# A change to a kernel

A Trainium2 kernel in raw Bass. Each change is traced through the code before it is run; then its result is given, and at the end why.

## The inputs

From the reference program:

~~~python
D_MODEL = 1024
BATCH = 1
SEQ = 512
DEPTH = 1
DEC_BATCH = 1
DEC_SEQ = 256
PAST_LEN = 128
HEAD_DIM = 64
A_Q_HEADS = 8
A_KV_HEADS = 2
A_GROUP = A_Q_HEADS // A_KV_HEADS
B_WINDOWS = (128, 512, 2048)
B_DILATIONS = (1, 4, 16)
B_N_GROUPS = len(B_WINDOWS)
B_HEADS_PER_GROUP = 4
B_HEADS = B_N_GROUPS * B_HEADS_PER_GROUP
D_FF = 4 * D_MODEL
GRID_W = 64
AXIAL_THETA = 10000.0
PARTIAL_THETA = 500000.0
PARTIAL_ROPE_DIM = HEAD_DIM // 4
Q_BLOCK = 128
EPS = 1e-6
A_Q_W = A_Q_HEADS * HEAD_DIM
A_KV_W = A_KV_HEADS * HEAD_DIM
B_W = B_HEADS * HEAD_DIM
B_OUT_W = B_HEADS_PER_GROUP * HEAD_DIM
IN_SPLITS = (A_Q_W, A_KV_W, A_KV_W, B_W, B_W, B_W, D_MODEL, D_MODEL)
IN_W = sum(IN_SPLITS)
kernel_name = "hybrid_axial_gqa_dilated_encoder"
_drawn_inputs = setup_inputs
def setup_inputs(seed: int = 0) -> dict:
    key = jax.random.key(seed)
    ks = jax.random.split(key, 13)
    f32 = jnp.float32
    def w(k, shape, fan_in):
        return jax.random.normal(k, shape, f32) * (fan_in ** -0.5)
    def gain(k, shape):
        return 1.0 + 0.02 * jax.random.normal(k, shape, f32)
    return {
        "x_prompt": jax.random.normal(ks[0], (BATCH, SEQ, D_MODEL), f32),
        "x_sample": jax.random.normal(ks[1], (DEC_BATCH, DEC_SEQ, D_MODEL), f32),
        "w_in": w(ks[2], (DEPTH, D_MODEL, IN_W), D_MODEL),
        "w_a_out": w(ks[3], (DEPTH, A_Q_W, D_MODEL), A_Q_W),
        "w_b_out": w(ks[4], (DEPTH, B_OUT_W, D_MODEL), B_OUT_W),
        "w_out": w(ks[5], (DEPTH, D_MODEL, D_MODEL), D_MODEL),
        "g_mix": gain(ks[6], (DEPTH, D_MODEL)),
        "q_gain": gain(ks[7], (DEPTH, HEAD_DIM)),
        "k_gain": gain(ks[8], (DEPTH, HEAD_DIM)),
        "g_mlp": gain(ks[9], (DEPTH, D_MODEL)),
        "w_up": w(ks[10], (DEPTH, D_MODEL, D_FF), D_MODEL),
        "w_down": w(ks[11], (DEPTH, D_FF, D_MODEL), D_FF),
        "g_final": gain(ks[12], (D_MODEL,)),
    }
def setup_inputs(seed=0):
    import zlib
    import numpy as np
    out = dict(_drawn_inputs(seed))
    spreads = {}
    factors = {'g_mix': 8.0, 'q_gain': 8.0, 'k_gain': 8.0, 'g_mlp': 9.121, 'g_final': 8.251}
    for name, (base, spread) in spreads.items():
        noise = np.random.default_rng([zlib.crc32(name.encode()), seed]).standard_normal(out[name].shape)
        drawn = base * np.exp(spread * noise) if base else spread * noise
        out[name] = __import__('jax').numpy.asarray(drawn.astype(out[name].dtype))
    for name, factor in factors.items():
        out[name] = (out[name] * factor).astype(out[name].dtype)
    return out
~~~

## The kernel

This version passes the check below. Parts that the changes do not touch are left out, as marked.

~~~python
from contextlib import ExitStack
import numpy as np
import concourse.bass as bass
from concourse import mybir
F32 = mybir.dt.float32
F32R = mybir.dt.float32r
ALU = mybir.AluOpType
ACT = mybir.ActivationFunctionType
AX_X = mybir.AxisListType.X
P = 128
D = 1024
KC = D // P
TILES, PROMPT_TILES = 6, 4
TOK = TILES * P
PROMPT, SAMPLE = 512, 256
HALF = TOK // 2
HD = 64
A_HEADS, A_KV, A_GROUP = 8, 2, 4
B_HEADS, B_GROUPS = 4, 3
FF = 4096
COLS = 512
EPS = 1e-6
SCALE = HD ** -0.5
# ... lines 24 to 29 stand in the diff
STAT_B = TILES * B_HEADS
STATS = STAT_A + B_GROUPS * STAT_B
# ... lines 32 to 63 left out
def make_schedule():
# ... lines 65 to 68 left out
    steps, units, finished, turned, fresh = [], [], set(), set(), []
    state = {"cut": 0, "tick": 0}
    def cuts(limit):
        for _ in range(limit):
            n = state["cut"]
            if n < len(owner) and (n < RING or owner[n - RING] in finished):
                steps.append(("hi", n))
                state["cut"] += 1
    def unit(name, i, count, rate=0, cut=2, between=None):
        need = len(owner) - owner[::-1].index(name)
        cuts(max(0, need - state["cut"]))
        assert state["cut"] >= need
        for j in range(rate - 1):
            steps.append(("part", name, i, sizes[name] * j // rate, sizes[name] * (j + 1) // rate))
            (between or attend)()
        steps.append(("unit", name, i))
        cuts(cut)
        if i == count - 1:
            finished.add(name)
# ... lines 88 to 105 left out
    def attend(count=1):
        for _ in range(count):
            for entry in list(fresh):
                entry[1] += 1
                if entry[1] > 2:
                    turned.add(entry[0])
                    fresh.remove(entry)
            prepare()
            if len(units) == state["tick"] and (branch_a or band or classes):
                new = next_unit()
                if new is None:
                    return
                units.append(new)
                if new[0] != "A":
                    units.append(next_unit())
            i = state["tick"]
            paired = i < len(units) and units[i][0] != "A" and i % 2 == 0
            if paired and units[i - 1][0] != "A":
                steps.append(("scores_pair", i))
            if 0 <= i - 2 < len(units):
                steps.append(("turn_p", i - 2))
            if paired and units[i - 1][0] == "A":
                steps.append(("scores_pair", i))
            if i < len(units):
                steps.append(("scores", i))
            if 0 <= i - 3 < len(units):
                steps.append(("pv", i - 3))
            state["tick"] += 1
    waiting = []
    def turn_next():
        b, t = waiting.pop(0)
        steps.append(("turn_qk", b, t))
        fresh.append([(b, t), 0])
    def rotated_unit(name, t, rate=0):
        unit(name, t, TILES, rate)
# ... lines 141 to 167 stand in the diff
                if waiting:
                    turn_next()
# ... lines 170 to 222 left out
class Plan:
    def __init__(self):
        self.blocks, self.units, self.steps = make_schedule()
        self.chunks = [c for _, chunks in self.blocks for c in chunks]
        self.start, self.index, self.size = {}, {}, {}
# ... lines 228 to 232 left out
        self.unit_no, self.turn_no, self.qk_no = {}, {}, {}
        self.split_no = {}
# ... lines 235 to 245 stand in the diff
            self.landed_total[n % RING] += 16 * len(c)
            self.landed.append(self.landed_total[n % RING])
# ... lines 248 to 254 stand in the diff
    w_up, w_down = w_up[0], w_down[0]
# ... lines 256 to 261 left out
    with ExitStack() as ctx:
        def sb(stack, name, shape, dt=F32):
            return stack.enter_context(nc.sbuf_tensor(name, shape, dt))
        def sem(name):
            return ctx.enter_context(nc.semaphore(name))
        st = ExitStack()
        ring_whole = sb(st, "ring_whole", [P, RING, COLS])
        st.close()
        ring_lo = sb(ctx, "ring_lo", [P, RING, COLS], F32R)
        ring_hi = sb(ctx, "ring_hi", [P, RING, COLS], F32R)
        act_hi = sb(ctx, "act_hi", [P, KC, TOK], F32R)
        act_lo = sb(ctx, "act_lo", [P, KC, TOK], F32R)
        ident = sb(ctx, "ident", [P, P])
# ... lines 275 to 280 left out
        rope_b = sb(ctx, "rope_b", [P, 10, 2, 16])
# ... lines 282 to 300 stand in the diff
        kT_a = sb(st, "kT_a", [P, A_KV, TOK], F32R)
        v_a = sb(st, "v_a", [P, TILES, A_KV * HD])
# ... lines 303 to 318 stand in the diff
        st.close()
        st = ExitStack()
        sb(st, "hold_o", [P, (21504 + 12288) // 4])
        oTa_hi = sb(st, "oTa_hi", [P, 4, TOK], F32R)
# ... lines 323 to 329 stand in the diff
        mixed_1 = sb(st, "mixed_1", [P, 4, TOK])
# ... lines 331 to 335 left out
        st = ExitStack()
# ... lines 337 to 341 left out
        x2 = sb(st, "x2", [P, TILES, D])
        gain_mlp = sb(st, "gain_mlp", [P, D])
        gain_fin = sb(st, "gain_fin", [P, D])
        xn2 = sb(st, "xn2", [P, 2, D])
# ... lines 346 to 356 left out
        def banks(name):
            return [ctx.enter_context(nc.psum_tensor(f"{name}{i}", [P, 512], F32)) for i in range(2)]
        unit_ps, score_ps, turn_ps, out_ps = banks("unit_ps"), banks("score_ps"), banks("turn_ps"), banks("out_ps")
        landed = [sem(f"landed{i}") for i in range(RING)]
        x_landed = [sem(f"x_landed{i}") for i in range(TILES)]
# ... lines 362 to 367 stand in the diff
        lo_cut = sem("lo_cut")
        squares = sem("squares")
        roots = sem("roots")
        xn_ready = sem("xn_ready")
        unit_done = sem("unit_done")
        unit_free = [sem(f"unit_free{i}") for i in range(2)]
        turned = sem("turned")
        turn_hi = sem("turn_hi")
        turn_free = [sem(f"turn_free{i}") for i in range(2)]
        qk_squares = sem("qk_squares")
        q_roots = sem("q_roots")
        k_roots = sem("k_roots")
        tok_ready = sem("tok_ready")
# ... lines 381 to 383 left out
        scored = sem("scored")
# ... lines 385 to 406 left out
        y_ready = sem("y_ready")
# ... lines 408 to 413 left out
        def free_of(sems, n):
            return sems[n % 2], n // 2 + 1
        def wait_bank(eng, sems, n):
            if n >= 2:
                eng.wait_ge(sems[n % 2], n // 2)
        def tokens_of(name, t):
            if name in ("v12", "qk1", "qk2"):
                return slice(t, PROMPT, 4) if t < PROMPT_TILES else slice(PROMPT + t - 4, TOK, 2)
# ... lines 422 to 427 stand in the diff
            kv, first = divmod(segs[0][0], A_GROUP)
            rows = slice(kv * HD, (kv + 1) * HD)
            return qT_a[rows, first:first + len(segs), t * P:(t + 1) * P], rows
        def class_order(branch, t):
# ... lines 432 to 444 stand in the diff
                        sp.dma_start(ring_whole[:, n % RING, at:at + width],
                                     matrices[matrix][row:row + P, col:col + width]).then_inc(landed[n % RING], 16)
# ... lines 447 to 464 stand in the diff
            sp.dma_start(rope_b[:, :, :, :], rope_b_tab).then_inc(tables_in, 16)
            load_chunks(range(2 * KC, N_CHUNKS))
            sp.wait_ge(unit_done, block_end(plan.index["wo0"]))
# ... lines 468 to 502 left out
        def _(pe):
# ... lines 504 to 510 left out
            def unit(name, i, end):
                n = plan.unit_no[("unit", name, i)]
                begin = begun.get(n, 0)
                begun[n] = end
                if begin == 0:
                    wait_bank(pe, unit_free, n)
# ... lines 517 to 524 stand in the diff
                if name == "yb0" and i == 0:
                    for c in range(2):
                        pe.wait_ge(*free_of(turn_free, plan.turn_no[("turn_b", 1, c)]))
                for k in range(begin, end):
                    if i == 0:
                        pe.wait_ge(lo_cut, first_chunk + k + 1)
# ... lines 531 to 537 left out
                    else:
# ... lines 539 to 541 left out
                        cols = slice(h * HALF, (h + 1) * HALF)
# ... lines 543 to 551 stand in the diff
                        pe.wait_ge(*free_of(turn_free, plan.turn_no[("turn_qk", name, tt)]))
# ... lines 553 to 618 left out
            def down(i, w):
# ... lines 620 to 622 left out
                for k in range(4):
# ... lines 624 to 626 left out
                    cols = slice(t * P, (t + 1) * P)
                    last = split_product(unit_ps[w % 2][:, :], (u_hi[:, k, cols], u_lo[:, k, cols]), ring(slot),
                                         k == 0, k == 3)
                last.then_inc(unit_done, 1)
            for s in steps:
                kind = s[0]
                if kind == "unit":
# ... lines 634 to 657 stand in the diff
                elif kind == "scores_pair":
# ... lines 659 to 691 left out
            with pe.Fori(1, MLP_STEPS) as i:
                for v in range(8):
                    up(i, v)
                for w in range(2 * TILES):
# ... lines 696 to 704 stand in the diff
            def cut_mlp(i, c):
                slot = (N_CHUNKS + c) % RING
                act.wait_ge(landed[slot], i * 16 + (plan.landed_total[slot] + 16))
                cut_hi(slot)
            def relu_of(i, v):
                act.wait_ge(scored, i * 8 + (len(units) + v + 1))
                act.activation(relu[:, v % 2, :], score_ps[v % 2][:, 0:HALF], ACT.Relu).then_inc(relu_done, 1)
            def norm(x_ap, junk, n):
                act.activation(junk, x_ap, ACT.Square, accum_out=ssq[:, n % 2:n % 2 + 1]).then_inc(squares, 1)
# ... lines 714 to 782 stand in the diff
                                   turn_ps[n % 2][:, :].rearrange("p (c t) -> p c t", c=4),
                                   ACT.Copy).then_inc(turn_hi, 1)
                elif kind == "turn_qk":
                    n, name, t = plan.turn_no[s], s[1], s[2]
                    act.wait_ge(turned, n + 1)
                    if name in ("qk1", "qk2"):
                        order = class_order(name[2], t)
# ... lines 790 to 902 left out
            for v in range(8):
# ... lines 904 to 910 stand in the diff
                norm(x2[:, t, :], xn2[:, t % 2, :], n)
        @block.vector
        def _(dve):
            chain = [0]
            def link(ins):
# ... lines 916 to 922 stand in the diff
                dve.wait_ge(roots, n + 1)
                link(dve.reciprocal(rms[:, n % 2:n % 2 + 1], rms[:, n % 2:n % 2 + 1]))
                return dve.scalar_tensor_tensor(dst, src, rms[:, n % 2:n % 2 + 1], gain, ALU.mult, ALU.mult)
            def lo_of_turn(hi, lo, src):
                return dve.tensor_tensor(lo, src, hi.bitcast(F32), ALU.subtract)
            def lo_of_half(hi, lo, src):
# ... lines 929 to 941 stand in the diff
                dve.tensor_reduce(sums, qk_sq[:, 0:width].rearrange("p (h d) -> p h d", d=HD), AX_X,
# ... lines 943 to 951 stand in the diff
                                           ALU.mult))
                pairs = buf.rearrange("p (h a x e) -> p h a x e", h=nh, a=2, x=2)
                turned_pairs = rot[:, 0:width].rearrange("p (h a x e) -> p h a x e", h=nh, a=2, x=2)
                sines = sin[:, pos, :].rearrange("p (a x e) -> p a x e", a=2, x=2)
                for x in range(2):
                    last = dve.tensor_tensor(turned_pairs[:, :, :, x, :], pairs[:, :, :, 1 - x, :],
                                             sines[:, :, x, :].unsqueeze(1).broadcast_to([P, nh, 2, 16]), ALU.mult)
# ... lines 959 to 969 stand in the diff
                dve.wait_ge(tok_ready, q)
# ... lines 971 to 1026 left out
            def take_out(u):
# ... lines 1028 to 1038 left out
                else:
                    tiles = ns // 2 if branch in "12" else 1
                    heads = ns // tiles
                    dst = o_b[:, int(branch), t:t + tiles, :].rearrange("p t (s x d) -> p t s x d", x=2, d=HD)
                    dst = dst[:, :, h // 2:h // 2 + heads, h % 2, :]
                    src = out_ps[u % 2][:, 0:ns * HD].rearrange("p (t s d) -> p t s d", t=tiles, s=heads)
                    last = dve.tensor_copy(dst, src)
# ... lines 1046 to 1060 stand in the diff
                        gain = qk_gain[:, j, :].unsqueeze(1).broadcast_to([P, PROMPT_TILES, HD])
                        dve.tensor_tensor(c[:, :, :], rope_raw[:, 0, :, :], gain, ALU.mult)
# ... lines 1063 to 1065 left out
                        for x in range(2):
                            last = dve.tensor_tensor(
                                out[:, :, :, x, :], raw_s[:, :, :, x, :],
# ... lines 1069 to 1075 stand in the diff
                    last = lo_of_turn(act_hi[at], act_lo[at],
                                      turn_ps[n % 2][:, :].rearrange("p (c t) -> p c t", c=4))
                    last.then_inc(turn_free[n % 2], 1)
# ... lines 1079 to 1086 stand in the diff
                    elif name[0] == "y":
# ... lines 1088 to 1094 stand in the diff
                                                     ALU.add, ALU.mult).then_inc(unit_free[n % 2], 1)
                        else:
                            part = mix_part[:, i % 2, :]
                            dve.scalar_tensor_tensor(part, gate[:, c, cols], 1.0, unit_ps[n % 2][:, 0:HALF],
                                                     ALU.add, ALU.mult).then_inc(unit_free[n % 2], 1)
                            dve.wait_ge(*free_of(unit_free, n))
# ... lines 1101 to 1165 left out
                elif kind == "weight":
                    dve.wait_ge(shares, 1)
                    for g, share in enumerate((w_0, w_c[:, :, 0:4], w_c[:, :, 4:8])):
# ... lines 1169 to 1171 left out
                        dve.tensor_tensor(part, part, share.unsqueeze(3).broadcast_to([P, TILES, B_HEADS, HD]),
                                          ALU.mult).then_inc(weighted, 1)
                elif kind == "up":
                    square_up(0, s[1])
                elif kind == "mix_lo" and s[1] >= 4:
                    c = s[1]
                    dve.wait_ge(mix_hi, mix_order.index(c) + 1)
# ... lines 1179 to 1185 stand in the diff
                for v in range(8):
                    square_up(i, v)
# ... lines 1188 to 1199 left out
def shape_tables():
    pos = np.arange(PROMPT)
    row, col = rope_angles(pos // 64, HD // 2, 10000.0), rope_angles(pos % 64, HD // 2, 10000.0)
# ... lines 1203 to 1205 left out
    rows = np.arange(P)
    order = [t * P + rows for t in range(4)] + [4 * rows + r for r in range(4)] + [2 * rows + r for r in range(2)]
# ... lines 1208 to 1216 left out
    mask = np.concatenate([band] + same, 1)
    out = {"rope_a_tab": a, "rope_b_tab": b, "mask_tab": mask, "ident_tab": np.eye(P)}
# ... lines 1219 to 1224 stand in the diff
    from concourse.bass_utils import run_bass_kernel_spmd
# ... lines 1226 to 1232 stand in the diff
    for name, n in (("y_prompt", PROMPT), ("y_sample", SAMPLE)):
        args.append(nc.dram_tensor(name, (1, n, D), F32, kind="ExternalOutput").ap())
# ... lines 1235 to 1237 left out
~~~

## The check

Each version is built for the chip and then run in the instruction-level simulator with its race detector on. The run must end, and the outputs must be finite and agree with the reference within bounds. A version can fail by a data race, a semaphore race, a deadlock, NaN or inf, wrong values, a read of memory that it has not written, or a refusal by the build. The simulator fills memory that was never written with NaN and refuses most reads of bytes that still belong to an earlier tile. The race detector takes semaphore waits and drains, with what follows from them, as order. Queue order serves between TensorE's matmuls and transposes, except in the row-tile case below; on another engine it does not order a compute instruction's write after an earlier compute instruction's read, whatever the distance. It also counts as data races, when nothing orders them, two engines on one PSUM bank and 32-partition quadrant, reads included; two matmuls from different row tiles of one tiling mode into one bank and quadrant; and two Pool instructions in which different Q7 cores both read or both write the same 16 partitions, the cores being counted from each operand's start partition. A wait on an engine's compute instruction covers its earlier compute instructions. Most reads of SBUF or PSUM bytes last written under another tensor's name are refused, padding included.

## Change 1, to the kernel above

~~~diff
--- before.py
+++ after.py
@@ -24,6 +24,7 @@
 RING = 16
 MLP_STEPS = FF // COLS
 NEG = -1.0e30
+TOK_BUFS = 5
 Q_A, K_A, V_A, Q_B, K_B, V_B, G_A, G_B = 0, 512, 640, 768, 1536, 2304, 3072, 4096
 GW = B_HEADS * HD
 STAT_A = TILES * A_HEADS
@@ -141,27 +142,33 @@
         waiting.append((name, t))
         while len(waiting) > 2:
             turn_next()
-    steps.append(("norm", 0))
-    cuts(2)
-    steps += [("turn", 0, 0), ("turn", 0, 1), ("norm", 1)]
-    cuts(3)
-    steps += [("part", "qa", 0, 0, 3), ("turn", 1, 0), ("turn", 1, 1)]
-    cuts(1)
-    steps += [("part", "qa", 0, 3, 4), ("part", "qa", 1, 0, 4), ("tables",), ("norm", 2)]
-    for k in range(4, KC - 1):
+    for k in range(KC):
+        steps.append(("x_turned", k, 0))
         cuts(1)
-        steps += [("part", "qa", t, k, k + 1) for t in range(2)]
-        if k == 5:
-            steps.append(("norm", 3))
-    steps += [("turn", 2, 0), ("turn", 2, 1), ("norm", 4), ("turn", 3, 0), ("turn", 3, 1)]
-    rotated_unit("qa", 0)
-    rotated_unit("qa", 1)
-    steps += [("part", "qa", 2, 0, 4), ("turn", 4, 0), ("turn", 4, 1), ("norm", 5)]
-    rotated_unit("qa", 2)
-    steps += [("part", "qa", 3, 0, 4), ("turn", 5, 0), ("turn", 5, 1)]
-    for t in range(3, TILES):
-        rotated_unit("qa", t)
-    for name, rate in (("kva", 3), ("qk0", 3), ("v12", 3), ("qk1", 3), ("qk2", 3)):
+        steps += [("x_turned", k, 1), ("qa_pass", k)]
+    finished.add("qa")
+    steps.append(("tables",))
+    for j in range(KC):
+        cuts(1)
+        if j < TILES:
+            steps.append(("norm", j))
+    steps.append(("roots",))
+    def take_qa(t):
+        steps.append(("take_qa", t))
+        waiting.append(("qa", t))
+    take_qa(0)
+    take_qa(1)
+    for t in range(TILES):
+        unit("kva", t, TILES, 3)
+        if t == 1:
+            steps += [("turn_r", 0), ("turn_r", 1)]
+        waiting.append(("kva", t))
+        if t + 2 < TILES:
+            take_qa(t + 2)
+        while len(waiting) > 3:
+            turn_next()
+        attend(1)
+    for name, rate in (("qk0", 3), ("v12", 3), ("qk1", 3), ("qk2", 3)):
         for t in range(TILES):
             if name == "v12":
                 unit(name, t, TILES, rate)
@@ -235,11 +242,11 @@
         for s in self.steps:
             if s[0] == "unit":
                 self.unit_no[s] = len(self.unit_no)
-            elif s[0] in ("turn", "turn_qk", "turn_p", "turn_a", "turn_b", "turn2"):
+            elif s[0] in ("turn_qk", "turn_r", "turn_p", "turn_a", "turn_b", "turn2"):
                 self.turn_no[s] = len(self.turn_no)
                 if s[0] == "turn_qk":
                     self.qk_no[s] = len(self.qk_no)
-                elif s[0] != "turn_p":
+                elif s[0] not in ("turn_p", "turn_r"):
                     self.split_no[s] = len(self.split_no)
         self.landed, self.landed_total = [], [0] * RING
         for n, c in enumerate(self.chunks):
@@ -248,7 +255,7 @@
 def stat_col(branch, t, h):
     return t * A_HEADS + h if branch == "A" else STAT_A + int(branch) * STAT_B + t * B_HEADS + h
 def build(nc, x_prompt, x_sample, w_in, w_a_out, w_b_out, w_out, g_mix, q_gain, k_gain, g_mlp, w_up,
-          w_down, g_final, rope_a_tab, rope_b_tab, mask_tab, ident_tab, y_prompt, y_sample):
+          w_down, g_final, rope_a_tab, rope_b_tab, mask_tab, ident_tab, x_turned, g_turned, y_prompt, y_sample):
     plan = Plan()
     blocks, units, steps = plan.blocks, plan.units, plan.steps
     matrices = {"w_in": w_in[0], "w_a_out": w_a_out[0], "w_b_out": w_b_out[0], "w_out": w_out[0]}
@@ -282,19 +289,23 @@
         neg_max = sb(ctx, "neg_max", [P, STATS])
         den = sb(ctx, "den", [P, STATS])
         eps = sb(ctx, "eps", [P, 1])
+        x_ssq = sb(ctx, "x_ssq", [P, TILES])
+        x_ms = sb(ctx, "x_ms", [P, TILES])
+        x_eps = sb(ctx, "x_eps", [P, TILES])
+        x_rms = sb(ctx, "x_rms", [P, TILES])
+        x_rms_c = sb(ctx, "x_rms_c", [P, TILES])
+        x_rms_row = sb(ctx, "x_rms_row", [P, TOK])
+        g_col = sb(ctx, "g_col", [P, KC])
         ssq = sb(ctx, "ssq", [P, 2])
         rms = sb(ctx, "rms", [P, 2])
         k_ssq = sb(ctx, "k_ssq", [P, A_KV])
         k_rms = sb(ctx, "k_rms", [P, A_KV])
         q_scale = sb(ctx, "q_scale", [P, STAT_A])
-        eps_q = sb(ctx, "eps_q", [P, 1])
         qk_sq = sb(ctx, "qk_sq", [P, 512])
         q_hi = sb(ctx, "q_hi", [P, 2, 2, P], F32R)
         q_lo = sb(ctx, "q_lo", [P, 2, 2, P], F32R)
         st = ExitStack()
-        x_in = sb(st, "x_in", [P, TILES, D])
-        gain_bc = sb(st, "gain_bc", [P, D])
-        xn = sb(st, "xn", [P, 2, D])
+        xT = sb(st, "xT", [P, KC, TOK])
         st.close()
         st = ExitStack()
         qT_a = sb(st, "qT_a", [P, 4, TOK])
@@ -303,16 +314,20 @@
         o_a = sb(st, "o_a", [P, TILES, A_HEADS * HD])
         probs = sb(st, "probs", [P, 2, 512])
         probsT = sb(st, "probsT", [P, 2, 512])
-        tok = sb(st, "tok", [P, 2, 512])
+        tok = sb(st, "tok", [P, TOK_BUFS, 512])
         rot = sb(st, "rot", [P, 512])
         qkT_c = sb(st, "qkT_c", [P, 4, 512])
         v_b = sb(st, "v_b", [P, TILES, B_GROUPS * GW])
         qkT_0 = sb(st, "qkT_0", [P, 4, TOK])
         st.close()
         st = ExitStack()
-        sb(st, "hold_r", [P, 52224 // 4])
+        sb(st, "hold_r", [P, 24576 // 4])
         rope_raw = sb(st, "rope_raw", [P, 2, PROMPT_TILES, HD])
         qk_gain = sb(st, "qk_gain", [P, 2, HD])
+        st.close()
+        st = ExitStack()
+        sb(st, "hold_n", [P, (41984 + TOK_BUFS * 2048 + 2048) // 4])
+        x_in = sb(st, "x_in", [P, TILES, D])
         st.close()
         st = ExitStack()
         o_b = sb(st, "o_b", [P, B_GROUPS, TILES, GW])
@@ -323,7 +338,7 @@
         oTa_lo = sb(st, "oTa_lo", [P, 4, TOK], F32R)
         oTb_hi = sb(st, "oTb_hi", [P, 2, TOK], F32R)
         oTb_lo = sb(st, "oTb_lo", [P, 2, TOK], F32R)
-        sb(st, "hold_g", [P, 4096 // 4])
+        sb(st, "hold_g", [P, 4096 // 4 + (TOK_BUFS - 2) * 512])
         gate = sb(st, "gate", [P, 4, TOK])
         st.close()
         st = ExitStack()
@@ -362,6 +377,18 @@
         ident_in = sem("ident_in")
         tables_in = sem("tables_in")
         gain_in = sem("gain_in")
+        xT_landed = [sem(f"xT_landed{k}") for k in range(KC)]
+        x_hi = sem("x_hi")
+        x_lo = sem("x_lo")
+        x_squares = sem("x_squares")
+        x_means = sem("x_means")
+        x_sqrt = sem("x_sqrt")
+        x_roots = sem("x_roots")
+        rms_spread = sem("rms_spread")
+        qa_done = sem("qa_done")
+        qa_free = sem("qa_free")
+        gate_ready = sem("gate_ready")
+        q_sums = sem("q_sums")
         rope_in = sem("rope_in")
         mlp_gains_in = sem("mlp_gains_in")
         hi_cut = sem("hi_cut")
@@ -422,6 +449,8 @@
             return slice(t * P, (t + 1) * P)
         def block_end(b):
             name = blocks[b][0]
+            if name == "qa":
+                return 0
             return plan.unit_no[("unit", name, 7 if name[0] in "gy" else TILES - 1)] + 1
         def queries(u):
             _, t, segs = units[u]
@@ -432,13 +461,21 @@
             return (int(branch) - 1) * TILES + t
         def class_buffer(branch, t):
             return class_order(branch, t) % 4
+        band_end = max(u for u, unit in enumerate(units) if unit[0] == "0") + 1
+        qa_banks = unit_ps + score_ps + out_ps
+        def piece(k, half):
+            return slice(None), k, slice(half * HALF, (half + 1) * HALF)
+        def gate_no(name, i):
+            return ["ga0", "gb0", "gb1", "ga1"].index(name) * 8 + i
         mix_order = [s[1] for s in steps if s[0] == "mix_hi"]
         block = ctx.enter_context(nc.Block())
         @block.sync
         def _(sp):
             def load_chunks(ns):
                 for n in ns:
-                    if n >= RING:
+                    if RING <= n < RING + KC:
+                        sp.wait_ge(qa_done, TILES)
+                    elif n >= RING:
                         sp.wait_ge(unit_done, block_end(plan.owner[n - RING]))
                     at = 0
                     for matrix, row, col, width in plan.chunks[n]:
@@ -447,18 +484,22 @@
                         at += width
             def load_x(t):
                 sp.dma_start(x_in[:, t, :], x_rows(t)).then_inc(x_landed[t], 16)
-            load_x(0)
-            sp.dma_start(gain_bc[:, :], g_mix[0].partition_broadcast(P)).then_inc(gain_in, 16)
+            def load_xT(k):
+                for half in range(2):
+                    sp.dma_start(xT[piece(k, half)], x_turned[k, :, half * HALF:(half + 1) * HALF])\
+                      .then_inc(xT_landed[k], 16)
+            load_xT(0)
+            for k in range(1, KC):
+                load_xT(k)
+                load_chunks([k])
             sp.dma_start(ident[:, :], ident_tab).then_inc(ident_in, 16)
-            load_chunks((0, 1))
-            load_x(1)
-            load_chunks(range(2, KC))
             sp.dma_start(rope_raw[:, :, :, :], rope_a_tab).then_inc(rope_in, 16)
             sp.dma_start(qk_gain[:, 0, :], q_gain[0].partition_broadcast(P)).then_inc(rope_in, 16)
             sp.dma_start(qk_gain[:, 1, :], k_gain[0].partition_broadcast(P)).then_inc(rope_in, 16)
-            for t in range(2, TILES):
-                load_x(t)
-            load_chunks(range(KC, 2 * KC))
+            for j in range(KC):
+                load_chunks([KC + j])
+                if j < TILES:
+                    load_x(j)
             sp.dma_start(band_mask[:, :], mask_tab[:, 0:3 * P]).then_inc(tables_in, 16)
             sp.dma_start(class_mask[:, :, :],
                          mask_tab[:, 3 * P:].rearrange("p (m c) -> p m c", m=3)).then_inc(tables_in, 16)
@@ -517,8 +558,8 @@
                 out = unit_ps[n % 2]
                 first_chunk, size = plan.start[name], plan.size[name]
                 token_major = name[:2] not in ("ga", "gb", "ya", "yb")
-                if name == "qa" and begin == 0:
-                    pe.wait_ge(*free_of(turn_free, plan.turn_no[("turn", i, 1)]))
+                if name == "kva" and i < 2 and begin == 0:
+                    pe.wait_ge(qa_free, i + 1)
                 if name == "ya0" and i == 0:
                     for t in (TILES - 2, TILES - 1):
                         pe.wait_ge(*free_of(turn_free, plan.turn_no[("turn_a", t)]))
@@ -543,9 +584,27 @@
                         last = split_product(out[:, 0:HALF], ring(slot, slice(c * P, (c + 1) * P)),
                                              (hi[:, k, cols], lo[:, k, cols]), k == 0, k == size - 1)
                 return last
+            def qa_pass(k):
+                for p in range(3):
+                    if p == 0:
+                        pe.wait_ge(hi_cut, k + 1)
+                    if p == 2:
+                        pe.wait_ge(lo_cut, k + 1)
+                    for t in range(TILES):
+                        if p < 2 and t % 3 == 0:
+                            pe.wait_ge((x_hi, x_lo)[p], 2 * k + t // 3 + 1)
+                        tokens = slice(t * P, (t + 1) * P)
+                        sta = (act_lo if p == 1 else act_hi)[:, k, tokens]
+                        mov = (ring_lo if p == 2 else ring_hi)[:, k, :]
+                        last = pe.matmul(qa_banks[t][:, :], sta, mov, start=(k == 0 and p == 0),
+                                         stop=(k == KC - 1 and p == 2))
+                        if k == KC - 1 and p == 2:
+                            last.then_inc(qa_done, 1)
             def scores_a(u):
                 _, t, segs = units[u]
                 bank = score_ps[u % 2]
+                if u == 0:
+                    pe.wait_ge(qa_free, TILES)
                 pe.wait_ge(queries_split, u + 1)
                 for name in ("qa", "kva"):
                     for tt in {t} | {seg[1] + seg[2] - 1 for seg in segs}:
@@ -634,24 +693,33 @@
                     unit(s[1], s[2], plan.size[s[1]]).then_inc(unit_done, 1)
                 elif kind == "part":
                     unit(s[1], s[2], s[4])
-                elif kind in ("turn", "turn2"):
+                elif kind == "qa_pass":
+                    qa_pass(s[1])
+                elif kind == "turn_r":
+                    n, j = plan.turn_no[s], s[1]
+                    pe.wait_ge(x_roots, 1)
+                    wait_bank(pe, turn_free, n)
+                    for c, t in enumerate(range(4) if j == 0 else range(4, TILES)):
+                        last = pe.matmul(turn_ps[n % 2][:, c * P:(c + 1) * P], x_rms[:, t:t + 1].broadcast_to([P, P]),
+                                         ident[:, :], start=True, stop=True)
+                    last.then_inc(turned, 1)
+                elif kind == "turn2":
                     n, t, half = plan.turn_no[s], s[1], s[2]
-                    if n == 0:
-                        pe.wait_ge(ident_in, 16)
-                    pe.wait_ge(xn_ready, t + 1 + (TILES if kind == "turn2" else 0))
+                    pe.wait_ge(xn_ready, t + 1)
                     wait_bank(pe, turn_free, n)
-                    src = xn if kind == "turn" else xn2
                     for c in range(4):
                         last = pe.transpose(turn_ps[n % 2][:, c * P:(c + 1) * P],
-                                            src[:, t % 2, (4 * half + c) * P:(4 * half + c + 1) * P], ident[:, :])
+                                            xn2[:, t % 2, (4 * half + c) * P:(4 * half + c + 1) * P], ident[:, :])
                     last.then_inc(turned, 1)
                 elif kind == "turn_qk":
                     n = plan.turn_no[s]
+                    if n == 0:
+                        pe.wait_ge(ident_in, 16)
                     pe.wait_ge(tok_ready, plan.qk_no[s] + 1)
                     wait_bank(pe, turn_free, n)
                     for c in range(1 if s[1] == "kva" else 4):
                         last = pe.transpose(turn_ps[n % 2][:, c * P:(c + 1) * P],
-                                            tok[:, plan.qk_no[s] % 2, c * P:(c + 1) * P], ident[:, :])
+                                            tok[:, plan.qk_no[s] % TOK_BUFS, c * P:(c + 1) * P], ident[:, :])
                     last.then_inc(turned, 1)
                 elif kind == "scores" and units[s[1]][0] == "A":
                     scores_a(s[1])
@@ -696,9 +764,10 @@
                     down(i, w)
         @block.scalar
         def _(act):
+            act.dma_start(g_col[:, :], g_turned).then_inc(gain_in, 16)
+            act.dma_start(ring_whole[:, 0, :], matrices["w_in"][0:P, Q_A:Q_A + COLS]).then_inc(landed[0], 16)
             act.wait_ge(dve_step, 1)
             class_at = [u for u, (branch, _, _) in enumerate(units) if branch in "12"]
-            band_end = max(u for u, unit in enumerate(units) if unit[0] == "0") + 1
             act.activation(rms[:, 0:1], eps[:, :], ACT.Sqrt)
             def cut_hi(slot):
                 act.activation(ring_hi[:, slot, :], ring_whole[:, slot, :], ACT.Copy).then_inc(hi_cut, 1)
@@ -714,69 +783,93 @@
                 act.wait_ge(squares, n + 1)
                 act.activation(rms[:, n % 2:n % 2 + 1], ssq[:, n % 2:n % 2 + 1], ACT.Sqrt, scale=1.0 / D,
                                bias=eps[:, :]).then_inc(roots, 1)
+            def tok_buffer(q):
+                if q >= TOK_BUFS:
+                    before = next(x for x, m in plan.qk_no.items() if m == q - TOK_BUFS)
+                    act.wait_ge(turned, plan.turn_no[before] + 1)
+                return tok[:, q % TOK_BUFS, :]
+            def take_qa(t):
+                q = plan.qk_no[("turn_qk", "qa", t)]
+                bank = qa_banks[t]
+                act.wait_ge(qa_done, t + 1)
+                buf = tok_buffer(q)
+                if q:
+                    act.wait_ge(qk_squares, q)
+                act.activation(qk_sq[:, :], bank[:, :], ACT.Square)
+                act.activation(buf.rearrange("p (g k d) -> p g k d", g=A_GROUP, k=A_KV),
+                               bank[:, :].rearrange("p (k g d) -> p g k d", k=A_KV, g=A_GROUP),
+                               ACT.Copy).then_inc(qa_free, 1)
             def take_unit(name, i):
                 n = plan.unit_no[("unit", name, i)]
                 bank = unit_ps[n % 2]
-                if name in ("qa", "kva", "qk0", "qk1", "qk2"):
+                if name in ("kva", "qk0", "qk1", "qk2"):
                     q = plan.qk_no[("turn_qk", name, i)]
                     act.wait_ge(unit_done, n + 1)
-                    if q >= 2:
-                        before = next(x for x, m in plan.qk_no.items() if m == q - 2)
-                        act.wait_ge(turned, plan.turn_no[before] + 1)
-                    if name in ("qa", "kva"):
-                        if q:
-                            act.wait_ge(qk_squares, q)
-                        width = COLS if name == "qa" else A_KV * HD
-                        act.activation(qk_sq[:, 0:width], bank[:, 0:width], ACT.Square)
-                    if name == "qa":
-                        act.activation(tok[:, q % 2, :].rearrange("p (g k d) -> p g k d", g=A_GROUP, k=A_KV),
-                                       bank[:, :].rearrange("p (k g d) -> p g k d", k=A_KV, g=A_GROUP),
-                                       ACT.Copy).then_inc(unit_free[n % 2], 1)
-                    elif name == "kva":
-                        act.activation(v_a[:, i, :], bank[:, P:2 * P], ACT.Copy)
-                        act.activation(v_b[:, i, 0:GW], bank[:, 2 * P:], ACT.Copy)
-                        act.activation(tok[:, q % 2, 0:P], bank[:, 0:P], ACT.Copy).then_inc(unit_free[n % 2], 1)
+                    buf = tok_buffer(q)
+                    if name == "kva":
+                        act.wait_ge(x_roots, 1)
+                        act.wait_ge(qk_squares, q)
+                        act.activation(qk_sq[:, 0:P], bank[:, 0:P], ACT.Square)
+                        act.activation(v_a[:, i, :], bank[:, P:2 * P], ACT.Copy, scale=x_rms[:, i:i + 1])
+                        act.activation(v_b[:, i, 0:GW], bank[:, 2 * P:], ACT.Copy, scale=x_rms[:, i:i + 1])
+                        act.activation(buf[:, 0:P], bank[:, 0:P], ACT.Copy).then_inc(unit_free[n % 2], 1)
                     else:
-                        act.activation(tok[:, q % 2, :], bank[:, :], ACT.Copy).then_inc(unit_free[n % 2], 1)
+                        if name != "qk0":
+                            act.wait_ge(rms_spread, 2)
+                        scale = (x_rms if name == "qk0" else x_rms_c)[:, i:i + 1]
+                        act.activation(buf, bank[:, :], ACT.Copy, scale=scale).then_inc(unit_free[n % 2], 1)
                     if name == "kva":
-                        if i == 0:
-                            act.wait_ge(qk_squares, TILES)
-                            act.activation(q_scale[:, :], q_scale[:, :], ACT.Sqrt,
-                                           bias=eps_q[:, :]).then_inc(q_roots, 1)
                         act.wait_ge(qk_squares, q + 1)
                         act.activation(k_rms[:, :], k_ssq[:, :], ACT.Sqrt, scale=1.0 / HD,
-                                       bias=eps[:, :]).then_inc(k_roots, 1)
+                                       bias=x_eps[:, i:i + 1]).then_inc(k_roots, 1)
+                    if name == "kva" and i == TILES - 1:
+                        act.wait_ge(q_sums, 1)
+                        act.activation(q_scale[:, :], q_scale[:, :], ACT.Sqrt).then_inc(q_roots, 1)
                 elif name == "v12":
                     act.wait_ge(unit_done, n + 1)
-                    act.activation(v_b[:, i, GW:], bank[:, :], ACT.Copy).then_inc(unit_free[n % 2], 1)
+                    act.wait_ge(rms_spread, 2)
+                    act.activation(v_b[:, i, GW:], bank[:, :], ACT.Copy, scale=x_rms_c[:, i:i + 1]).then_inc(unit_free[n % 2], 1)
                 elif name[0] == "g":
-                    order = ["ga0", "gb0", "gb1", "ga1"].index(name)
-                    if order == 0:
-                        act.wait_ge(scored, band_end)
-                    else:
-                        act.wait_ge(*free_of(unit_free, plan.unit_no[("unit", ["ya0", "yb0", "yb1"][order - 1], i)]))
-                    act.wait_ge(unit_done, n + 1)
-                    act.activation(gate[:, i // 2, i % 2 * HALF:(i % 2 + 1) * HALF], bank[:, 0:HALF], ACT.Tanh,
-                                   scale=0.5).then_inc(unit_free[n % 2], 1)
+                    c, h = i // 2, i % 2
+                    part = gate[:, c, h * HALF:(h + 1) * HALF]
+                    act.wait_ge(*free_of(unit_free, n))
+                    act.activation(part, part, ACT.Tanh, scale=0.5).then_inc(gate_ready, 1)
             for s in steps:
                 kind = s[0]
                 if kind == "hi":
                     n = s[1]
                     act.wait_ge(landed[n % RING], plan.landed[n])
                     cut_hi(n % RING)
+                elif kind == "x_turned":
+                    k, half = s[1], s[2]
+                    if k == 0:
+                        act.wait_ge(gain_in, 16)
+                    act.wait_ge(xT_landed[k], 16 * (half + 1))
+                    act.activation(act_hi[piece(k, half)], xT[piece(k, half)], ACT.Copy,
+                                   scale=g_col[:, k:k + 1]).then_inc(x_hi, 1)
                 elif kind == "norm":
                     t = s[1]
                     act.wait_ge(x_landed[t], 16)
-                    if t >= 2:
-                        act.wait_ge(turned, plan.turn_no[("turn", t - 2, 1)] + 1)
-                    norm(x_in[:, t, :], xn[:, t % 2, :], t)
+                    act.activation(x_in[:, t, :], x_in[:, t, :], ACT.Square,
+                                   accum_out=x_ssq[:, t:t + 1]).then_inc(x_squares, 1)
+                elif kind == "roots":
+                    act.wait_ge(x_means, 1)
+                    act.activation(x_rms[:, :], x_ms[:, :], ACT.Sqrt).then_inc(x_sqrt, 1)
+                elif kind == "take_qa":
+                    take_qa(s[1])
+                elif kind == "turn_r":
+                    n, j = plan.turn_no[s], s[1]
+                    first, width = (0, PROMPT) if j == 0 else (PROMPT, SAMPLE)
+                    act.wait_ge(turned, n + 1)
+                    act.activation(x_rms_row[:, first:first + width], turn_ps[n % 2][:, 0:width],
+                                   ACT.Copy).then_inc(turn_free[n % 2], 1)
                 elif kind == "norm2":
                     t = s[1]
                     act.wait_ge(*free_of(unit_free, plan.unit_no[("unit", "wo1", t)]))
                     if t >= 2:
                         act.wait_ge(turned, plan.turn_no[("turn2", t - 2, 1)] + 1)
-                    norm(x2[:, t, :], xn2[:, t % 2, :], TILES + t)
-                elif kind in ("turn", "turn2"):
+                    norm(x2[:, t, :], xn2[:, t % 2, :], t)
+                elif kind == "turn2":
                     n, t, half = plan.turn_no[s], s[1], s[2]
                     act.wait_ge(turned, n + 1)
                     act.activation(act_hi[:, 4 * half:4 * half + 4, t * P:(t + 1) * P],
@@ -904,7 +997,7 @@
                 relu_of(MLP_STEPS - 1, v)
                 cut_mlp(MLP_STEPS - 1, KC + v)
             for t in range(TILES):
-                n = 2 * TILES + t
+                n = TILES + t
                 act.wait_ge(*free_of(unit_free, N_UNITS + 2 * TILES * (MLP_STEPS - 1) + 2 * t + 1))
                 if t >= 2:
                     act.wait_ge(y_ready, t - 1)
@@ -916,7 +1009,6 @@
                 chain[0] += 1
                 ins.then_inc(dve_step, 1)
                 dve.wait_ge(dve_step, chain[0])
-            dve.memset(eps_q[:, :], HD * EPS)
             link(dve.memset(eps[:, :], EPS))
             assert SCALE * SCALE * HD == 1
             def normed(n, dst, src, gain):
@@ -929,13 +1021,15 @@
                 return dve.scalar_tensor_tensor(lo, src, 0.5, hi.bitcast(F32), ALU.mult, ALU.subtract)
             def rotate_a(name, t):
                 q = plan.qk_no[("turn_qk", name, t)]
-                n = plan.unit_no[("unit", name, t)]
                 nh = A_HEADS if name == "qa" else A_KV
                 width = nh * HD
-                buf = tok[:, q % 2, 0:width]
+                buf = tok[:, q % TOK_BUFS, 0:width]
                 pos = t % PROMPT_TILES
                 cos, sin = (rope_qc, rope_qs) if name == "qa" else (rope_kc, rope_ks)
-                dve.wait_ge(*free_of(unit_free, n))
+                if name == "qa":
+                    dve.wait_ge(qa_free, t + 1)
+                else:
+                    dve.wait_ge(*free_of(unit_free, plan.unit_no[("unit", name, t)]))
                 if q:
                     dve.wait_ge(tok_ready, q)
                 sums = q_scale[:, t * A_HEADS:(t + 1) * A_HEADS] if name == "qa" else k_ssq[:, :]
@@ -943,9 +1037,6 @@
                                   ALU.add).then_inc(qk_squares, 1)
                 heads = buf.rearrange("p (h d) -> p h d", d=HD)
                 if name == "kva":
-                    if t == 0:
-                        dve.wait_ge(q_roots, 1)
-                        link(dve.reciprocal(q_scale[:, :], q_scale[:, :]))
                     dve.wait_ge(k_roots, t + 1)
                     link(dve.reciprocal(k_rms[:, :], k_rms[:, :]))
                     link(dve.tensor_tensor(heads, heads, k_rms[:, :].unsqueeze(2).broadcast_to([P, nh, HD]),
@@ -959,11 +1050,27 @@
                 link(last)
                 link(dve.tensor_tensor(heads, heads, cos[:, pos, :].unsqueeze(1).broadcast_to([P, nh, HD]), ALU.mult))
                 dve.tensor_tensor(buf, buf, rot[:, 0:width], ALU.add).then_inc(tok_ready, 1)
+            def scale_queries():
+                heads = q_scale[:, :].rearrange("p (t h) -> p t h", h=A_HEADS)
+                dve.scalar_tensor_tensor(heads, x_eps[:, :].unsqueeze(2).broadcast_to([P, TILES, A_HEADS]), float(HD),
+                                         heads, ALU.mult, ALU.add).then_inc(q_sums, 1)
+                dve.wait_ge(q_roots, 1)
+                link(dve.reciprocal(q_scale[:, :], q_scale[:, :]))
+            def scale_gate(name, i):
+                n = plan.unit_no[("unit", name, i)]
+                c, h = i // 2, i % 2
+                if gate_no(name, i) == 0:
+                    dve.wait_ge(scored, band_end)
+                    dve.wait_ge(rms_spread, 2)
+                dve.wait_ge(unit_done, n + 1)
+                cols = slice(h * HALF, (h + 1) * HALF)
+                dve.tensor_tensor(gate[:, c, cols], unit_ps[n % 2][:, 0:HALF], x_rms_row[:, cols],
+                                  ALU.mult).then_inc(unit_free[n % 2], 1)
             def rotate_b(name, t):
                 q = plan.qk_no[("turn_qk", name, t)]
                 n = plan.unit_no[("unit", name, t)]
                 row = t % PROMPT_TILES if name == "qk0" else 4 + t
-                front = tok[:, q % 2, :].rearrange("p (h d) -> p h d", d=HD)[:, :, 0:16]
+                front = tok[:, q % TOK_BUFS, :].rearrange("p (h d) -> p h d", d=HD)[:, :, 0:16]
                 other = rot[:, 0:P].rearrange("p (h d) -> p h d", d=16)
                 cos = rope_b[:, row, 0, :].unsqueeze(1).broadcast_to([P, 8, 16])
                 dve.wait_ge(*free_of(unit_free, n))
@@ -1046,15 +1153,35 @@
                     last.then_inc(out_read, 1)
             for s in steps:
                 kind = s[0]
-                if kind in ("norm", "norm2"):
+                if kind == "x_turned":
+                    k, half = s[1], s[2]
+                    if k == 0 and half == 0:
+                        dve.wait_ge(gain_in, 16)
+                    dve.wait_ge(x_hi, 2 * k + half + 1)
+                    dve.scalar_tensor_tensor(act_lo[piece(k, half)], xT[piece(k, half)], g_col[:, k:k + 1],
+                                             act_hi[piece(k, half)].bitcast(F32), ALU.mult,
+                                             ALU.subtract).then_inc(x_lo, 1)
+                elif kind == "roots":
+                    dve.wait_ge(x_squares, TILES)
+                    link(dve.tensor_scalar(x_ms[:, :], x_ssq[:, :], 1.0 / D, EPS, ALU.mult, ALU.add))
+                    dve.tensor_scalar(x_eps[:, :], x_ms[:, :], EPS, None, ALU.mult).then_inc(x_means, 1)
+                    dve.wait_ge(x_sqrt, 1)
+                    dve.reciprocal(x_rms[:, :], x_rms[:, :]).then_inc(x_roots, 1)
+                elif kind == "turn_r" and s[1] == 1:
+                    dve.wait_ge(*free_of(turn_free, plan.turn_no[("turn_r", 0)]))
+                    dve.wait_ge(*free_of(turn_free, plan.turn_no[s]))
+                    for first, r in ((0, 4), (PROMPT, 2)):
+                        row = x_rms_row[:, first:first + r * P].rearrange("p (a r) -> p r a", r=r)
+                        picked = rot[:, 0:r * P].rearrange("p (r a) -> p r a", r=r)
+                        link(dve.tensor_tensor(picked, row, ident[:, :].unsqueeze(1).broadcast_to([P, r, P]), ALU.mult))
+                        dve.tensor_reduce(x_rms_c[:, first // P:first // P + r], picked, AX_X,
+                                          ALU.add).then_inc(rms_spread, 1)
+                elif kind == "take_qa":
+                    rotate_a("qa", s[1])
+                elif kind == "norm2":
                     t = s[1]
-                    if kind == "norm":
-                        dve.wait_ge(x_landed[t], 16)
-                        dve.wait_ge(gain_in, 16)
-                        normed(t, xn[:, t % 2, :], x_in[:, t, :], gain_bc[:, :]).then_inc(xn_ready, 1)
-                    else:
-                        dve.wait_ge(mlp_gains_in, 32)
-                        normed(TILES + t, xn2[:, t % 2, :], x2[:, t, :], gain_mlp[:, :]).then_inc(xn_ready, 1)
+                    dve.wait_ge(mlp_gains_in, 32)
+                    normed(t, xn2[:, t % 2, :], x2[:, t, :], gain_mlp[:, :]).then_inc(xn_ready, 1)
                 elif kind == "tables":
                     dve.wait_ge(rope_in, 48)
                     for c, sn, j in ((rope_qc, rope_qs, 0), (rope_kc, rope_ks, 1)):
@@ -1069,7 +1196,7 @@
                                 other[:, :, 1 - x, :].unsqueeze(1).broadcast_to([P, PROMPT_TILES, 2, 16]),
                                 ALU.mult)
                     link(last)
-                elif kind in ("turn", "turn2"):
+                elif kind == "turn2":
                     n, t, half = plan.turn_no[s], s[1], s[2]
                     dve.wait_ge(turn_hi, plan.split_no[s] + 1)
                     at = (slice(None), slice(4 * half, 4 * half + 4), slice(t * P, (t + 1) * P))
@@ -1079,8 +1206,12 @@
                 elif kind == "unit":
                     name, i = s[1], s[2]
                     n = plan.unit_no[s]
-                    if name in ("qa", "kva"):
+                    if name == "kva":
                         rotate_a(name, i)
+                        if i == TILES - 1:
+                            scale_queries()
+                    elif name[0] == "g":
+                        scale_gate(name, i)
                     elif name in ("qk0", "qk1", "qk2"):
                         dve.wait_ge(tables_in, 48)
                         rotate_b(name, i)
@@ -1088,7 +1219,7 @@
                         c, h = i // 2, i % 2
                         cols = slice(h * HALF, (h + 1) * HALF)
                         into = mixed[int(name[2])][:, c, cols]
-                        dve.wait_ge(*free_of(unit_free, plan.unit_no[("unit", "g" + name[1:], i)]))
+                        dve.wait_ge(gate_ready, gate_no("g" + name[1:], i) + 1)
                         dve.wait_ge(unit_done, n + 1)
                         if name in ("ya0", "yb1"):
                             dve.scalar_tensor_tensor(into, gate[:, c, cols], 1.0, unit_ps[n % 2][:, 0:HALF],
@@ -1179,7 +1310,7 @@
                     dve.tensor_tensor(act_lo[:, c, :], mixed_1[:, c - 4, :], act_hi[:, c, :].bitcast(F32),
                                       ALU.subtract).then_inc(mix_ready_1, 1)
             def output(t):
-                normed(2 * TILES + t, x2[:, t, :], x2[:, t, :], gain_fin[:, :]).then_inc(y_ready, 1)
+                normed(TILES + t, x2[:, t, :], x2[:, t, :], gain_fin[:, :]).then_inc(y_ready, 1)
             for w in range(2 * TILES):
                 add_down(0, w)
             with dve.Fori(1, MLP_STEPS - 1) as i:
@@ -1219,6 +1350,7 @@
     return {k: np.ascontiguousarray(v, dtype=np.float32) for k, v in out.items()}
 _INS = ["x_prompt", "x_sample", "w_in", "w_a_out", "w_b_out", "w_out", "g_mix", "q_gain", "k_gain", "g_mlp",
         "w_up", "w_down", "g_final"]
+_TURNED = ["x_turned", "g_turned"]
 _TABLES = ["rope_a_tab", "rope_b_tab", "mask_tab", "ident_tab"]
 def kernel(**inputs):
     import concourse.bacc as bacc
@@ -1226,7 +1358,10 @@
     nc = bacc.Bacc("TRN2", target_bir_lowering=False, num_devices=1, dynamic_dma_scratch_size=2048)
     arrays, args = {}, []
     tables = shape_tables()
-    for name in _INS + _TABLES:
+    rows = np.concatenate([np.asarray(inputs["x_prompt"])[0], np.asarray(inputs["x_sample"])[0]])
+    tables["x_turned"] = rows.T.reshape(KC, P, TOK)
+    tables["g_turned"] = np.asarray(inputs["g_mix"])[0].reshape(KC, P).T
+    for name in _INS + _TABLES + _TURNED:
         a = np.ascontiguousarray(inputs[name] if name in inputs else tables[name])
         arrays[f"in_{name}"] = a
         args.append(nc.dram_tensor(f"in_{name}", a.shape, mybir.dt.from_np(a.dtype), kind="ExternalInput").ap())
~~~

### Trace

1. The diff, hunk by hunk:
   - Constant: `TOK_BUFS = 5`.
   - Schedule: token-normalising turns go. `x_turned`, `qa_pass`, `roots`, `take_qa` and `turn_r` come in, and `kva` is interleaved with `take_qa`.
   - Plan: `turn_r` gets a `turn_no` but no `split_no`.
   - Arguments: `x_turned` and `g_turned` added.
   - SBUF: six x tensors and `g_col` added and `eps_q` removed; `xT` replaces `gain_bc` and `xn` and takes the old place of `x_in`, which moves. `tok` has 5 buffers, `hold_r` and `hold_g` are re-sized, and `hold_n` is added.
   - Semaphores: twelve new names, `xT_landed` to `q_sums`.
   - Helpers: `block_end`, `band_end`, `qa_banks`, `piece`, `gate_no`.
   - Sync queue: `load_xT`, and the ring wait on `qa_done`.
   - PE: `qa_pass`, `qa_free` waits, `turn_r`, and `tok` index modulo 5.
   - ACT: two DMAs, `tok_buffer`, `take_qa`, row scales, `roots`, gate Tanh in place.
   - DVE: `rotate_a` waits, `scale_queries`, `scale_gate`, `x_turned`, `roots`, the gather in `turn_r`.
   - Host: two more arrays.

2. Overlay offsets inside the scratch region.
   - `qT_a` starts at 0, `kT_a` 12288, `v_a` 18432, `o_a` 21504, `probs` 33792, `probsT` 37888, `tok` 41984, `rot` 52224, `qkT_c` 54272, `v_b` 62464, `qkT_0` 80896, with the end at 93184.
   - `xT` takes 0 to 24576 and `rope_raw` starts at 24576, so they do not meet. `x_in` starts at 41984 + 10240 + 2048 = 54272 and ends at 78848, clear of `tok` and `rot`.
   - `gate` starts at 33792 + 12288·2 + 6144·2 + 10240 = 80896, exactly over `qkT_0`, as intended.
   - The region grows 6144 bytes and the fixed part about 3.2 KB. Six lines of the fixed part (275 to 280) are left out, so the total cannot be formed exactly. A rough total is close to the limit, which leaves some risk of a refused build.

3. Could `v_b` overwrite `x_in` while it is being read? `kva` does `act.wait_ge(x_roots, 1)` before writing `v_b`. DVE raises `x_roots` after `dve.wait_ge(x_squares, TILES)`, the last in-place Square. The wait orders them.

4. `qa_pass` uses six banks, one per token tile. For k = 0, p = 0 it has `start=True`; every later pass adds.
   - The Trainium skill's PSUM page says a first matmul clears its whole bank's bits on the quadrants written. Here each group has a bank alone, so no group clears another's.
   - `hi_cut` k+1, `x_hi` 2k+1 and 2k+2, `x_lo` likewise and `lo_cut` k+1 gate the operands.
   - The banks are released by `qa_free`: `kva` 0 and 1 wait for 1 and 2, and `scores_a(0)` waits for 6. No bank is reused early among the printed users.

5. Could the ring or the `tok` rotation block? Chunks 16 to 23 wait for `qa_done` at 6, which needs chunks 0 to 7 only. `take_qa` with q ≥ 5 waits for the turn of q − 5. The schedule holds at most three waiting turns, plus the ones just appended, so the awaited turn stands earlier in PE's stream. No cycle appears.

6. Does `turn_r` read `ident` before it lands? In iteration t = 0 of the schedule, `waiting` becomes qa0, qa1, kva0, qa2, length 4, so qa0 is turned first and has n = 0 with `pe.wait_ge(ident_in, 16)`. `turn_r` 0 and 1 follow as n = 1 and 2 on the same queue. DVE's use of `ident` comes after `turn_free` of both, hence after that wait.

7. The values of the gather. `x_rms[:, t:t+1]` broadcast as the stationary operand against the identity gives a row of `x_rms`, written to `x_rms_row`. Masking by `ident` and summing over a picks token 4p + r for the prompt and 2p + r for the sample, which matches `tokens_of`.

8. The ordering of the gather on `rot`:
   - `link(dve.tensor_tensor(picked, row, ...))`
   - `dve.tensor_reduce(x_rms_c[...], picked, AX_X, ALU.add).then_inc(rms_spread, 1)`

   Trip 0 (first = 0, r = 4): the multiply writes `rot[:, 0:512]`, `link` waits for it, and the reduce reads `rot[:, 0:512]` and raises `rms_spread` to 1. Trip 1 (first = 512, r = 2): the multiply writes `rot[:, 0:256]`.

   What makes trip 1's write wait for trip 0's read? `link` issues its wait after the instruction it is given, so trip 1's wait follows the write. Nothing waits on `rms_spread` on DVE between the two, and no drain stands there. The check says that queue order on DVE does not order a write after an earlier read. The Trainium skill's VectorE page likewise says that the pipeline flush is a start gap and not a fence. So bytes 0 to 1023 of `rot` per partition are read by one instruction and written by the next, unordered.

9. The same buffer at the entrance of the gather. `turn_r` follows `unit("kva", 1)`, whose `rotate_a` ends with `dve.tensor_tensor(buf, buf, rot[:, 0:width], ALU.add).then_inc(tok_ready, 1)`. Elsewhere the next user of `rot` does `dve.wait_ge(tok_ready, q)`. Here DVE waits only for `turn_free`. PE by then has waited for `tok_ready` at 1, the qa0 rotation, and ACT only for `qk_squares` and `unit_done`. None of them follows the add of kva1. This read of `rot[:, 0:128]` is therefore also unordered with trip 0's write of `rot[:, 0:512]`.

10. The other new DVE pieces.
    - In `roots`, `link` separates `x_ms` from its reader, and `x_sqrt` precedes the reciprocal.
    - In `scale_queries`, `q_sums` and `q_roots` hand `q_scale` back and forth, but the first read comes after reduces covered by k_roots of kva 5.
    - In the gates, `scale_gate` writes after `scored` at `band_end`; ACT then waits for `unit_free` and raises `gate_ready`, on which the `y` step waits.
    - These close on the printed waits.

11. Weighing. The unordered write after read inside the two-trip loop of `turn_r` is met on every schedule, early in the run, and step 9 adds a second on the same buffer. Values would probably come out right in time order, so the race report would come first. A refused build for space is the chief alternative, since the left-out lines hide the total. The forecast is a data race on `rot`.

Verdict before the run: it fails with a data race (chance of passing: 6 in 100).

### Result

The version failed with a semaphore race.

~~~text
SemaphoreRace: Activation (I-5576) waits for semaphore $125 xT_landed0 >= 16, which can be met by SP (I-52) (incremented it to 16) and also by SP (I-53) (incremented it to 32): on hardware the wait may pass after either.
~~~

## Trying a fix

The message says that Activation's wait for xT_landed0 >= 16 can be met by either of two SP DMAs. They are the two trips of the half loop in load_xT(0): both add 16 to xT_landed[k], and nothing orders them. The added wait 16 * (half + 1) asks for 16 before it reads half 0, but the first 16 increments may mix those of both transfers or belong to half 1. The same holds for all eight k. A repair can give each half its own count. Waiting for 32 for both halves would also serve, but would give up starting on half 0 early. Steps 8 and 9 also found unordered reads of rot in turn_r; the multiplies there need a wait on tok_ready before the loop and one on rms_spread after each reduce, which also covers the next rotation.

~~~diff
--- before.py
+++ after.py
@@ -378,5 +378,5 @@
         tables_in = sem("tables_in")
         gain_in = sem("gain_in")
-        xT_landed = [sem(f"xT_landed{k}") for k in range(KC)]
+        xT_landed = [sem(f"xT_landed{k}") for k in range(2 * KC)]
         x_hi = sem("x_hi")
         x_lo = sem("x_lo")
@@ -488,5 +488,5 @@
                 for half in range(2):
                     sp.dma_start(xT[piece(k, half)], x_turned[k, :, half * HALF:(half + 1) * HALF])\
-                      .then_inc(xT_landed[k], 16)
+                      .then_inc(xT_landed[2 * k + half], 16)
             load_xT(0)
             for k in range(1, KC):
@@ -845,5 +845,5 @@
                     if k == 0:
                         act.wait_ge(gain_in, 16)
-                    act.wait_ge(xT_landed[k], 16 * (half + 1))
+                    act.wait_ge(xT_landed[2 * k + half], 16)
                     act.activation(act_hi[piece(k, half)], xT[piece(k, half)], ACT.Copy,
                                    scale=g_col[:, k:k + 1]).then_inc(x_hi, 1)
@@ -1169,4 +1169,5 @@
                     dve.reciprocal(x_rms[:, :], x_rms[:, :]).then_inc(x_roots, 1)
                 elif kind == "turn_r" and s[1] == 1:
+                    dve.wait_ge(tok_ready, plan.qk_no[("turn_qk", "kva", 1)] + 1)
                     dve.wait_ge(*free_of(turn_free, plan.turn_no[("turn_r", 0)]))
                     dve.wait_ge(*free_of(turn_free, plan.turn_no[s]))
@@ -1177,4 +1178,5 @@
                         dve.tensor_reduce(x_rms_c[:, first // P:first // P + r], picked, AX_X,
                                           ALU.add).then_inc(rms_spread, 1)
+                        dve.wait_ge(rms_spread, 1 + first // PROMPT)
                 elif kind == "take_qa":
                     rotate_a("qa", s[1])
~~~

Each half now has one DMA on its own semaphore, so 16 can only mean that half. The tok_ready wait asks for 5, which the rotations of qa0, qa1, kva0, qa2 and kva1 have supplied before turn_r; the rms_spread waits ask for 1 and 2 right after those increments. None can block. Eight more semaphores are needed, and $125 leaves room below 256. The remaining risk is another fault in left-out users of the new buffers and banks. Chance of passing: 77 in 100.

The patched version passed the check.

The run confirms that with one semaphore per half the check passes; the patched version was not run on a chip. The patch cures the fault and keeps the early start on half 0. It uses eight more semaphores and makes DVE wait out each reduce of the gather. The waits on `tok_ready` and `rms_spread` had no run of their own, so the run does not prove that each is needed.

## Why change 1 failed

The deciding rule is on the Trainium skill's DMA page: a DMA's sixteen increments come from engines that finish independently, DMAs on one queue are not completion-ordered, and two in flight on one semaphore can fill each other's count.

Before the change each token tile had one DMA and its own `x_landed[t]`, so 16 was the full count.

On a chip ACT could cut stale columns into `act_hi`; the page reports stale reads of this kind on trn2.

The trace in hindsight. No step tested `xT_landed`. Step 4 took `x_hi` as a gate without asking what ACT's wait behind it proves, though the two DMAs of `load_xT` and ACT's wait for half of their total were both printed. ACT meets that wait before any `turn_r`. Step 11's forecast that a data race on `rot` would be reported was therefore wrong in kind, though the version did fail.

Steps 8 and 9 name unordered uses of `rot`, and the patched version adds waits at both places. They rest on the printed lines and the check's rule; no printed run reports that race.

Step 9's claim that ACT had waited only for `qk_squares` and `unit_done` leaves out printed waits such as `act.wait_ge(x_roots, 1)`. DVE raises `x_roots` before the add of kva1, so the conclusion stands. Step 2 left the space total open; the build did succeed.

To carry over. When several DMAs raise one semaphore, check every wait below the full total. An intermediate count does not say which DMA has landed, unless each DMA that the wait does not count is ordered after the wait, or after the increments that the wait counts.
